# A change to a kernel

A Trainium2 kernel in Tile. Each change is traced through the code before it is run; then its result is given, and at the end why.

## The inputs

From the reference program:

~~~python
D_MODEL = 1024
BATCH = 1
SEQ = 256
DEPTH = 1
HEAD_DIM = 64
HEADS_DIFF = 4
HEADS_MOBA = 8
N_HEADS_TOTAL = HEADS_DIFF + HEADS_MOBA
DIFF_WIDTH = HEADS_DIFF * 2 * HEAD_DIM
MOBA_WIDTH = HEADS_MOBA * HEAD_DIM
MIX_WIDTH = DIFF_WIDTH + MOBA_WIDTH
IN_PROJ_WIDTH = 3 * MIX_WIDTH
DIFF_Q_BLOCK = 128
MOBA_BLOCK = 256
MOBA_TOPK = 3
MOBA_Q_CHUNK = 16
NUM_BUCKETS = 32
MAX_DISTANCE = 2048
N_GROUPS = 4
EXPERTS_PER_GROUP = 8
N_EXPERTS = N_GROUPS * EXPERTS_PER_GROUP
EXPERTS_PER_TOKEN = 2
EXPERT_HIDDEN = 256
DISPATCH_CHUNK = 256
RMS_EPS = 1e-6
NEG_INF = -1e30
DEPTH_2 = 2
N_A = DEPTH_2 // 2
N_B = DEPTH_2 - N_A
EXPAND = 2
D_INNER = EXPAND * D_MODEL
SSM_HEAD_DIM = 64
SSM_HEADS = D_INNER // SSM_HEAD_DIM
HEADS_PER_GROUP = SSM_HEADS // N_GROUPS
D_STATE = 128
CONV_K = 4
CONV_DIM = D_INNER + 2 * N_GROUPS * D_STATE
IN_PROJ_DIM = 2 * D_INNER + 2 * N_GROUPS * D_STATE + SSM_HEADS
CHUNK = 128
DT_MIN = 0.001
DT_MAX = 0.1
SB_HEAD_DIM = 64
SB_BLOCK = 128
def setup_inputs(seed=0):
    out = dict(first_inputs(seed))
    for name, value in second_inputs(seed + 1).items():
        if name != "x":
            out[name + "_2"] = value
    return out
def setup_inputs(seed=0):
    import zlib
    import numpy as np
    out = dict(_drawn_inputs(seed))
    spreads = {}
    factors = {'lambda_q1': 8.0,
     'moba_q_g': 3.306,
     'moba_k_g': 3.092,
     'm_conv_b_2': 6.623,
     'm_D_2': 2.779,
     'kv_norm_2': 4.254,
     'k_norm_2': 8.0,
     's_norm_2': 4.474,
     'q_norm_2': 8.0,
     'ple_norm_2': 6.426}
    for name, (base, spread) in spreads.items():
        noise = np.random.default_rng([zlib.crc32(name.encode()), seed]).standard_normal(out[name].shape)
        drawn = base * np.exp(spread * noise) if base else spread * noise
        out[name] = __import__('jax').numpy.asarray(drawn.astype(out[name].dtype))
    for name, factor in factors.items():
        out[name] = (out[name] * factor).astype(out[name].dtype)
    return out
~~~

## The kernel

This version passes the check below. Parts that the changes do not touch are left out, as marked.

~~~python
import math
from contextlib import ExitStack
from itertools import islice
import concourse.bass as bass
import concourse.tile as tile
from concourse import mybir
from concourse._compat import with_exitstack
F = mybir.dt.float32
R = mybir.dt.float32r
BF = mybir.dt.bfloat16
I32 = mybir.dt.int32
AF = mybir.ActivationFunctionType
OP = mybir.AluOpType
AX = mybir.AxisListType
PSUM = bass.MemoryType.PSUM
DRAM = bass.MemoryType.DRAM
ENG = mybir.EngineType
P = 128
SEQ = 256
D = 1024
# ... lines 21 to 39 left out
W386 = 386
# ... lines 41 to 45 left out
LAG = 2
# ... lines 47 to 55 left out
    live = [[g, n, 0] for g, n in parts]
    while live:
        live.sort(key=lambda a: a[2] / a[1])
# ... lines 59 to 66 left out
        for _ in g:
# ... lines 68 to 71 left out
class Ring:
# ... lines 73 to 75 left out
        self.tiles, self.where, self.issued, self.used, self.ended = {}, {}, 0, 0, 0
    def add(self, name, pool, slots, bufs=None, once=False):
# ... lines 78 to 80 left out
    def fill(self):
        while self.issued < len(self.specs):
# ... lines 83 to 87 left out
            pool, bufs, _ = self.pools[name]
# ... lines 89 to 104 left out
class Halves:
    def __init__(self, tiles):
        self.tiles = tiles
    def __getitem__(self, key):
        k = key[1]
        if isinstance(k, slice):
            return self.tiles[k.start // 4][key[0], :, key[2], key[3]]
        return self.tiles[k // 4][key[0], k % 4, key[2], key[3]]
class Dense:
    def __init__(self, nc, ring, pool, bufs, plan):
        self.nc, self.ring, self.pool, self.bufs, self.plan, self.n = nc, ring, pool, bufs, plan, 0
        self.ready, self.left, self.cur, self.half, self.behind, self.after = [], 0, None, 0, None, None
# ... lines 117 to 119 left out
    def refill(self):
# ... lines 121 to 128 left out
        else:
            wh = self.pool.tile([P, 2, 512], R, name="wh", tag="wh", bufs=self.bufs)
            wl = self.pool.tile([P, 2, 512], R, name="wl", tag="wl", bufs=self.bufs)
# ... lines 132 to 134 left out
        if hi == "a":
            i = nc.scalar.activation(whf, w, AF.Copy)
# ... lines 137 to 140 left out
        if self.pieces:
            for j, early in enumerate(self.pieces):
                i = nc.vector.tensor_tensor(wl[:, j, :], w[:, 512 * j:512 * j + 512], wh[:, j, :].bitcast(F), op=OP.subtract)
                self.after(i, early)
            self.pieces = None
        elif lo == "v":
            i = nc.vector.tensor_tensor(wl.rearrange("p a b -> p (a b)"), w, whf.bitcast(F), op=OP.subtract)
            if self.behind:
                self.after(i, self.behind[1])
        else:
            nc.gpsimd.tensor_tensor(wl.rearrange("p a b -> p (a b)"), w, whf.bitcast(F), op=OP.subtract)
        self.ready.append((wh, wl))
# ... lines 153 to 157 left out
    def pop(self):
        if not self.ready:
            self.refill()
        return self.ready.pop(0)
@with_exitstack
def tile_network(ctx, tc, A, out, dbg=None):
# ... lines 164 to 166 left out
    ringp = ctx.enter_context(tc.tile_pool(name="ringp", bufs=1, reuse_waits="tile"))
    small = ctx.enter_context(tc.tile_pool(name="small", bufs=4))
    phM = ExitStack()
    ringx = phM.enter_context(tc.tile_pool(name="ringx", bufs=1, reuse_waits="tile"))
    psum = ctx.enter_context(tc.tile_pool(name="psum", bufs=1, space=PSUM))
    phP = ExitStack()
    banks = [phP.enter_context(tc.tile_pool(name="banksA", bufs=1, space=PSUM, reuse_waits="tile"))]
    nosync = mybir.DependencyInfo(mybir.DependencyClass.NoSync, mybir.DependencyReason.DATA)
    latest = {}
    def mm(o, lhsT, rhs, **kw):
        i = nc.tensor.matmul(o, lhsT, rhs, **kw)
        key = o.tensor.name
        if key in latest:
            tc.add_manual_dep(i.ins, latest[key], nosync, reason="order within a bank")
        latest[key] = i.ins.name
        return i
    def after(late, early):
        tc.add_manual_dep(late.ins, early.ins.name, nosync, reason="order")
    def ps(tag, bufs, pool=psum):
# ... lines 186 to 193 stand in the diff
        return ps("pv", 1)
    def pool(stack, name, side="left"):
        return stack.enter_context(tc.tile_pool(name=name, bufs=1, side=side, reuse_waits="tile"))
    def dump(name, ap):
        if name in dbg:
            nc.sync.dma_start(dbg[name], ap)
# ... lines 200 to 209 left out
    ident, gcs = idg[:, 0:P], idg[:, P:184]
# ... lines 211 to 214 left out
    moe = [A["wm"][i] for i in range(96)]
    specs = [A["wi"][i] for i in range(12)] + [A["wo"][i] for i in range(4)]
    specs += moe[:36] + [A["pw"][0]] + moe[36:60] + [A["pw"][1]] + moe[60:]
    specs += [A["m1"][i] for i in range(28)]
    specs += [A["pg"][i] for i in range(4)]
    specs += [A["ks"][i] for i in range(16)]
    specs += [A["so"][i] for i in range(4)]
    specs += [A["pg"][4 + i] for i in range(4)]
    ring = Ring(nc, specs, MOE_END)
    first = ringx.tile([P, 2, D], F, name="first", tag="wt", bufs=2)
    u1 = Halves([ringx.tile([P, 4, 2, SEQ], R, name=f"u1{i}", tag="wu", bufs=2) for i in range(2)])
    x_dram = A["x"].rearrange("(t p) d -> p t d", p=P)
    nc.sync.dma_start(x[:, :, 0:512], x_dram[:, :, 0:512])
    nc.scalar.dma_start(idg, A["idg"])
    nc.scalar.dma_start(x[:, :, 512:D], x_dram[:, :, 512:D])
    ring.add("w", ringp, 3, NKEEP)
    nc.sync.dma_start(sm, A["sm"])
    oh = work.tile([33, 384], F, name="oh", tag="wt", bufs=2)
    nc.sync.dma_start(oh, A["oh"])
    lamv = work.tile([P, 4, 64], F, name="lamv", tag="e", bufs=3)
    nc.sync.dma_start(lamv.rearrange("p a b -> p (a b)"),
                      bass.AP(tensor=A["lam"].tensor, offset=A["lam"].offset, ap=[[0, P], [1, 256]]))
    nc.sync.dma_start(cst, A["cst"])
# ... lines 238 to 241 left out
    def keep_warm(n, behind, bank=None):
        pz = bank or ps_tp()
        for _ in range(n):
# ... lines 245 to 259 left out
    waiting = {}
    def feed(t, c, outs, src=None):
        if t == 0:
            waiting[c] = [ps_tp(), ps_tp()]
# ... lines 264 to 266 left out
        for b in range(4):
            i = nc.tensor.transpose(pts[b // 2][:, b % 2 * SEQ + t * P:b % 2 * SEQ + t * P + P],
                                    src[:, b * P:(b + 1) * P], ident)
# ... lines 270 to 272 left out
        for j, dst in outs:
            for b in range(4):
# ... lines 275 to 277 left out
                i = nc.scalar.activation(hi, p2, AF.Copy, scale=gain_of(j, k))
# ... lines 279 to 301 left out
    def nat(dense, xT, groups, evac, bank=ps_dn, by_token=False):
        for group in groups:
            acc = [bank(), bank()]
            for ui, (c, kb) in enumerate(group):
                halves_ = []
                order = ((0, 0), (1, 0), (0, 1), (1, 1)) if by_token else ((0, 0), (0, 1), (1, 0), (1, 1))
                for at, (hf, tok) in enumerate(order):
# ... lines 309 to 322 left out
                    if at % 2:
# ... lines 324 to 326 left out
                        elif at == 3:
                            dense.refill()
                            dense.refill()
    def trans(dense, xT, evac):
        acc = [ps_dn(), ps_dn()]
        for h4 in range(4):
            wh, wl = dense.pop()
            for fp in range(2):
                for k in range(2):
                    kk = 2 * h4 + k
                    for f in range(2):
                        fs = slice((2 * fp + f) * P, (2 * fp + f + 1) * P)
                        o = acc[fp][:, f * SEQ:(f + 1) * SEQ]
                        mm(o, wh[:, k, fs], xT[:, kk, 0, :], start=kk == 0 and f == 0, stop=False, skip_group_check=True)
                        mm(o, wh[:, k, fs], xT[:, kk, 1, :], start=False, stop=False, skip_group_check=True)
                        mm(o, wl[:, k, fs], xT[:, kk, 0, :], start=False, stop=kk == 7, skip_group_check=True)
                    yield
# ... lines 344 to 350 left out
    def head_norm(p, acc, rtok, gain, dst, tok, kb, back=False):
# ... lines 352 to 362 left out
        later.append([1, scaled])
        def turned():
            pt = ps_tp()
            for b in range(4):
                nc.tensor.transpose(pt[:, b * P:(b + 1) * P], sq[:, b * P:(b + 1) * P], ident)
            p4 = pt.rearrange("p (b t) -> p b t", b=4)
            nc.scalar.activation(dst[:, kb:kb + 4, tok * P:(tok + 1) * P], p4[:, :, ::-1] if back else p4, AF.Copy,
                                 scale=gain)
        later.append([DELAY, turned])
    dense = Dense(nc, ring, whl, NHALF - 1, ())
    dense.extra = ringx.tile([P, 2, 2, 512], R, name="whl", tag="wn", bufs=1)
    dense.allow(16)
    keep_warm(START[0], None, ps_pv())
    dense.refill()
    for c in range(2):
        for t in range(2):
            last = feed(t, c, [(0, u1)])
            if c == 0 and START[1 + t]:
                keep_warm(START[1 + t], latest["turned"], ps_pv())
# ... lines 382 to 397 left out
    yT = Halves([q.tile([P, 4, 2, SEQ], R, name=f"yT{i}", tag=f"pp{1 - i}") for i, q in enumerate((ppool, pp0))])
    def proj(names):
        for n in names:
            bank = ps_at if n == "qd" else ps_dn
            if n[0] == "v":
                dst = vd if n == "vd" else vm
                yield from nat(dense, u1, [[(0, 0), (0, 4)]],
                               lambda tok, c, acc: nc.scalar.activation(dst[:, tok, :], acc, AF.Copy, scale=r1[tok]),
                               bank, n == "vm")
            else:
                g = {"qd": gcol[:, 0:1], "kd": S("kg_d"), "qm": gcol[:, 1:2], "km": S("kg_m")}[n]
                yield from nat(dense, u1, [[(0, 0), (0, 4)]],
                               lambda tok, c, acc: head_norm(None, acc, r1[tok], g, qT[n], tok, 0, n[0] == "q"), bank,
# ... lines 411 to 417 stand in the diff
                mm(pa[:, cols], q[rows, blk, qs], k[rows, blk, ks], start=True, stop=True)
        return pas
    def softmax(pa, b):
        e = work.tile([P, 384], F, name="e", tag="e", bufs=3)
        mx = small.tile([P, 2], F, name="mx", tag="mx")
        nc.vector.tensor_tensor_reduce(e[:, 0:P], pa[:, 0:P], b[:, P:SEQ], 1.0, -3e38, OP.add, OP.max, mx[:, 0:1])
        nc.vector.tensor_tensor_reduce(e[:, P:384], pa[:, P:384], b, 1.0, -3e38, OP.add, OP.max, mx[:, 1:2])
        nc.vector.tensor_scalar(mx, mx, -1.0, None, op0=OP.mult)
        sums = small.tile([P, 2], F, name="sums", tag="sums")
        exps.append(nc.scalar.activation(e[:, 0:P], e[:, 0:P], AF.Exp, bias=mx[:, 0:1], accum_out=sums[:, 0:1]))
        nc.scalar.activation(e[:, P:384], e[:, P:384], AF.Exp, bias=mx[:, 1:2], accum_out=sums[:, 1:2])
# ... lines 429 to 434 left out
    def transposed(w):
        pt = ps_tp()
        for b in range(3):
            nc.tensor.transpose(pt[:, b * P:(b + 1) * P], w[:, b * P:(b + 1) * P], ident)
        wt = work.tile([P, 384], F, name="wt", tag="wt", bufs=2)
        nc.scalar.activation(wt, pt[:, 0:384], AF.Copy)
        return wt
    W = {}
    def diff_first(h):
        pas = products(qT["qd"], qT["kd"], h, (0, 1))
        e0, r0 = softmax(pas[0], bias[0][:, h, :])
        yield
        e1, r1_ = softmax(pas[1], bias[0][:, h, :])
# ... lines 448 to 453 left out
    def forward(b, acc):
        two = [yT[:, b, i, slice(0, SEQ)].rearrange("p (t s) -> p t s", t=2) for i in range(2)]
        return two[0], two[1], acc[:, 0:SEQ].rearrange("p (t s) -> p t s", t=2)[:, :, ::-1]
    def diff_second(h):
        wt = transposed(W.pop(h))
        yield
        pv = ps_pv()
        vh = vd[:, :, h * P:(h + 1) * P]
        mm(pv[:, 0:P], wt[:, 0:P], vh[:, 0, :], start=True, stop=True)
        mm(pv[:, P:SEQ], wt[:, P:SEQ], vh[:, 0, :], start=True, stop=False)
        mm(pv[:, P:SEQ], wt[:, SEQ:384], vh[:, 1, :], start=False, stop=True)
        s2 = small.tile([P, 2], F, name="s2", tag="s2")
        o = work.tile([P, SEQ], F, name="o", tag="o", bufs=1)
        nc.scalar.activation(o[:, 0:P], pv[:, 0:P], AF.Square, accum_out=s2[:, 0:1])
        nc.scalar.activation(o[:, P:SEQ], pv[:, P:SEQ], AF.Square, accum_out=s2[:, 1:2])
        r = rsqrt(s2, 2, 1.0 / 128)
        yield
        nc.vector.tensor_tensor(o.rearrange("p (t d) -> p t d", t=2), pv[:, 0:SEQ].rearrange("p (t d) -> p t d", t=2),
                                r[:, :, None].to_broadcast([P, 2, P]), op=OP.mult)
        yield
        yield
        pt = ps_tp()
        for t in range(2):
            nc.tensor.transpose(pt[:, t * P:(t + 1) * P], o[:, t * P:(t + 1) * P], ident)
        yh, yl, yin = forward(h, pt)
        nc.scalar.activation(yh, yin, AF.Copy, scale=gcol[:, 3:4])
        nc.vector.scalar_tensor_tensor(yl, yin, gcol[:, 3:4], yh.bitcast(F), op0=OP.mult, op1=OP.subtract)
    def diff_all():
        for h in range(5):
            if h < 4:
                yield from diff_first(h)
                yield
            if h > 0:
                yield from diff_second(h - 1)
                yield
    def moba_first(h):
# ... lines 490 to 494 left out
        yield
    def pv_pair(pv, wt, i, v):
        rows = slice(64 * i, 64 * i + 64)
        nc.tensor.matmul(pv[rows, 0:SEQ], v[:, 0, :], wt[:, 0:SEQ], start=True, stop=False, skip_group_check=True)
        nc.tensor.matmul(pv[rows, P:SEQ], v[:, 1, :], wt[:, SEQ:384], start=False, stop=True, skip_group_check=True)
    def moba_all():
        pv = None
        for h in range(9):
            if h < 8:
                yield from moba_first(h)
                if h == 3:
                    ring.add("ws", ringx, 1)
            if h > 0:
                j = h - 1
                wt = transposed(W.pop(j))
                yield
                if j % 2 == 0:
                    pv = ps_pv()
                pv_pair(pv, wt, j % 2, vm[:, :, j * 64:(j + 1) * 64])
                if j % 2:
                    b = 4 + j // 2
                    yh, yl, yin = forward(b, pv)
                    nc.scalar.activation(yh, yin, AF.Copy)
                    nc.vector.tensor_tensor(yl, yin, yh.bitcast(F), op=OP.subtract)
# ... lines 519 to 525 stand in the diff
    ldram = dramp.tile([12, 384], F, name="ldram")
    nc.gpsimd.dma_start(ldram, lrow)
    def load_bias(i):
        nc.sync.dma_start(bias[i], bass.AP(tensor=ldram.tensor, offset=ldram.offset + i * 4 * 384,
                                           ap=[[1, P], [384, 4], [1, SEQ]]))
    for i in range(3):
# ... lines 532 to 537 left out
    nc.scalar.activation(le2, ls2, AF.Exp)
    nlam = pers.tile([P, 1], F, name="nlam")
    lam_init = 0.8 - 0.6 * math.exp(-0.3 * 0)
    nc.vector.scalar_tensor_tensor(nlam, le2[:, 1:2], -lam_init, le2[:, 0:1], op0=OP.add, op1=OP.subtract)
# ... lines 542 to 562 left out
    pr = ps_pv()
# ... lines 564 to 567 left out
    nc.scalar.activation(cnt_b, cst[:, CS["le"][0]:CS["one"][1]], AF.Copy)
# ... lines 569 to 571 left out
    def turn(t, c):
        if t == 0:
            waiting[c] = [ps_tp(), ps_tp()]
        for b in range(4):
            nc.tensor.transpose(waiting[c][b // 2][:, b % 2 * SEQ + t * P:b % 2 * SEQ + t * P + P],
                                x[:, t, (4 * c + b) * P:(4 * c + b + 1) * P], ident)
        if t == 0:
            return
        for b2 in range(2):
# ... lines 581 to 584 left out
            else:
                nc.scalar.activation(xTr[:, k:k + 2, :], p2, AF.Copy)
    def logits(t, c):
        for k in range(4 * c, 4 * c + 4):
            mm(lg[:, t, :], xTr[:, k, t * P:(t + 1) * P], rt[:, k, :], start=k + t == 0, stop=k == 7,
               skip_group_check=True)
    for i, _ in enumerate(nat(dense, yT, [[(0, 4)], [(1, 4)]], add_and_square)):
# ... lines 592 to 595 left out
    turn(1, 1)
    logits(1, 0)
    logits(0, 1)
    logits(1, 1)
    dump("x1", x)
    for t in range(2):
# ... lines 602 to 607 stand in the diff
    def ps_gx():
        return ps("gx", 1, banks[0])
    mw = pool(phB, "workB")
    ring.add("pp0", pp0, 1, once=True)
    ring.add("xr", mw, NREST)
    ring.add("xt", ra, 1, once=True)
# ... lines 614 to 622 left out
    for t in range(2):
        nc.vector.scalar_tensor_tensor(ohg[:, t, :], gl[:, t, :], gm[:, t:t + 1], C("rev")[:, 0:4], op0=OP.is_equal,
# ... lines 625 to 627 left out
    nc.vector.tensor_tensor(ohg, rev, gf[:, :, None].to_broadcast([P, 2, 4]), op=OP.is_equal)
# ... lines 629 to 633 left out
    nc.vector.tensor_tensor(gd, gl, gm[:, :, None].to_broadcast([P, 2, 4]), op=OP.subtract)
# ... lines 635 to 639 left out
    before = C("before").rearrange("p (e f) -> p e f", e=8)
    rank = rt_tile([2, 8], "rank")
    mine, other = e8[:, :, :, None].to_broadcast([P, 2, 8, 8]), e8[:, :, None, :].to_broadcast([P, 2, 8, 8])
    nc.vector.tensor_tensor(eq, other, mine, op=OP.is_equal)
# ... lines 644 to 653 left out
    pc = ps_tp()
    mm(pc[:, 0:64], cnt_b[:, 0:P], asg.rearrange("p t e -> p (t e)"), start=True, stop=False, skip_group_check=True)
    mm(pc[:, 32:64], cnt_b[:, P:2 * P], asg[:, 0, :], start=False, stop=True, skip_group_check=True)
    pos = rt_tile([2, 32], "pos")
    nc.vector.tensor_tensor(pos, pc[:, 0:64].rearrange("p (t e) -> p t e", t=2), asg, op=OP.mult)
    def dispatch(g):
        for t in range(2):
            i = nc.vector.tensor_tensor(disp[g][:, t], C("i1")[:, None, :].to_broadcast([P, 4, CAP]),
                                        pos[:, t, 4 * g:4 * g + 4, None].to_broadcast([P, 4, CAP]), op=OP.is_equal)
        return i
    d0 = dispatch(0)
    pn = ps_tp()
    for t in range(2):
        mm(pn[:, 0:32], cnt_b[:, P:2 * P], asg[:, t, :], start=t == 0, stop=t == 1)
# ... lines 668 to 672 left out
    after(nc.vector.tensor_scalar(oh1, rank, 0.0, None, op0=OP.is_equal), d0)
    after(nc.vector.tensor_scalar(oh2, rank, 1.0, None, op0=OP.is_equal), d0)
    wo1, wo2 = rt_tile([2, 8], "wo1"), rt_tile([2, 8], "wo2")
    m1, m2 = rt_tile([2], "m1"), rt_tile([2], "m2")
    after(nc.vector.tensor_reduce(m1, e8, axis=AX.X, op=OP.max), d0)
    nc.vector.tensor_tensor(wo2, e8, oh2, op=OP.mult)
    nc.vector.tensor_reduce(m2, wo2, axis=AX.X, op=OP.add)
    for t in range(2):
        nc.scalar.activation(gd[:, t, :], gd[:, t, :], AF.Exp, scale=r2[t])
# ... lines 682 to 684 left out
    nc.vector.tensor_tensor(dm, m2, m1, op=OP.subtract)
    for t in range(2):
        exps.append(nc.scalar.activation(dm[:, t:t + 1], dm[:, t:t + 1], AF.Exp, scale=r2[t]))
# ... lines 688 to 699 left out
    def overflow():
        flag = nc.values_load(over[0:1, 0:1], min_val=0, max_val=1)
        with tc.If(flag > 0):
            xTr = ra.tile([P, 8, SEQ], F, name="oxTr", tag="xt", bufs=1)
            for t in range(2):
                xn = mw.tile([P, D], F, name="oxn", tag="xg", bufs=1)
                nc.vector.tensor_scalar(xn, x[:, t, :], r2[t], None, op0=OP.mult)
                for k in range(8):
                    pt = ps_tp()
# ... lines 709 to 712 left out
            with tc.For_i(0, 8, 1) as gv:
                for e4 in range(4):
# ... lines 715 to 733 left out
                    for t in range(2):
# ... lines 735 to 738 left out
                        pt = ps_tp()
# ... lines 740 to 750 left out
    def combine_T(g):
# ... lines 752 to 754 left out
        pt = ps_tp()
# ... lines 756 to 759 left out
        sw = small.tile([P, 1], F, name="sw", tag="sw")
        nc.vector.tensor_reduce(sw, pt[:, 0:SEQ], axis=AX.X, op=OP.add)
        return cmb, sw
    def gather(g, j, xg):
# ... lines 764 to 767 left out
        for b in range(4):
            pg_ = pgs[b // cut]
            ks = slice((4 * j + b) * P, (4 * j + b + 1) * P)
# ... lines 771 to 780 left out
    def slot_scale(g):
        pt = ps_tp()
# ... lines 783 to 790 left out
    def load_pT(i):
        pT.append(mw.tile([P, 2, SEQ], F, name="pT", tag="pT", bufs=1))
        nc.gpsimd.dma_start(pT[i], A["pT"][:, i])
    def ple_proj(i):
        pp.append((pp0, ppool)[i].tile([P, 2, D], F, name=f"pp{i}", tag=f"pp{i}"))
        w = ring.take().rearrange("p (k n) -> p k n", k=2)
        for t in range(2):
            for c in range(2):
# ... lines 799 to 801 left out
                nc.scalar.activation(pp[i][:, t, c * 512:(c + 1) * 512], pp_, AF.Copy, scale=0.5)
# ... lines 803 to 805 left out
    nc.gpsimd.dma_start(wdt, A["mdt"])
# ... lines 807 to 814 left out
    def next_xg(g):
        if g == 7:
            return xg
        disp.append(new_disp())
# ... lines 819 to 826 left out
    for g in range(8):
        pgu = ps_pv()
        for k in range(8):
# ... lines 830 to 832 left out
            for e in range(4):
                in_turn(nc.tensor.matmul(pgu[32 * e:32 * e + 32, :], xg[:, k, 32 * e:32 * e + 32],
                                         w[:, e * 512:(e + 1) * 512], start=k == 0, stop=k == 7,
                                         skip_group_check=True, tile_position=(0, 32 * e)))
# ... lines 837 to 843 left out
        cmb, sw = combine_T(g)
        warm(g, 4)
        pt = ps_tp()
        for k in range(2):
            i = nc.tensor.transpose(pt[:, k * P:(k + 1) * P], sl[:, k * P:(k + 1) * P], ident)
# ... lines 849 to 851 left out
        nc.vector.tensor_copy(hT, pt[:, 0:SEQ].rearrange("p (k t) -> p k t", k=2))
        for c in range(2):
            po = ps_tp()
            for k in range(2):
                w = ring.take()
                for e in range(4):
                    in_turn(nc.tensor.matmul(po[32 * e:32 * e + 32, :], hT[:, k, 32 * e:32 * e + 32],
                                             w[:, e * 512:(e + 1) * 512], start=k == 0, stop=k == 1,
                                             skip_group_check=True, tile_position=(0, 32 * e)))
# ... lines 861 to 863 left out
            nc.scalar.activation(oe, po, AF.Copy, scale=sw)
            for t in range(2):
                i = mm(sums_of[t][c], cmb[:, t, :], oe, start=g == 0, stop=g == 7, skip_group_check=True)
# ... lines 867 to 875 left out
        if g == 1:
            latest.clear()
            overflow()
            latest.clear()
            ring.add("xo", ra, 1)
            ring.add("xt", ra, 1)
            xg = next_xg(g)
        if g == 2:
            ple_proj(0)
            load_pT(1)
        if g == 4:
            ple_proj(1)
# ... lines 888 to 893 stand in the diff
    whl = pool(ctx, "whlC")
    dense = Dense(nc, ring, whl, NHALF_C, POOL_HALVES)
    dense.after = after
    dense.allow(len(specs) - ring.used)
    phC, phT = ExitStack(), ExitStack()
    uw = pool(ctx, "halves")
    cw = pool(phC, "workC")
    tw = pool(phT, "tmpC", "right")
    def halves(name):
        return Halves([uw.tile([P, 4, 2, SEQ], R, name=f"{name}{i}", tag=f"u{i}", bufs=1) for i in range(2)])
    u = halves("uC")
    rC = [small.tile([P, 1], F, name="rC", tag="rC") for _ in range(2)]
# ... lines 906 to 909 left out
    for c in range(2):
        xn = [tw.tile([P, 512], F, name="xn", tag="xn", bufs=4) for _ in range(2)]
# ... lines 912 to 915 left out
        dense.refill()
    for _ in range(NHALF_C - 3):
        dense.refill()
    dense.behind = None
    def time_steps():
        wdh = tw.tile([P, 8, 32], R, name="wdh")
# ... lines 922 to 928 stand in the diff
            mm(pdt[H32, 0:SEQ], wdh[:, k, :], u[:, k, 1, :], start=False, stop=False)
            mm(pdt[H32, 0:SEQ], wdl[:, k, :], u[:, k, 0, :], start=False, stop=k == 7)
        dta, dtr, dtu, dtl, dtd = (tw.tile([32, SEQ], F, name=n) for n in ("dta", "dtr", "dtu", "dtl", "dtd"))
        nc.vector.tensor_scalar(dtr, pdt[H32, 0:SEQ], S("dtb")[H32], None, op0=OP.add)
        nc.scalar.activation(dta, dtr, AF.Abs)
        nc.scalar.activation(dta, dta, AF.Exp, scale=-1.0)
        nc.vector.tensor_scalar(dtu, dta, 1.0, None, op0=OP.add)
        nc.scalar.activation(dtl, dtu, AF.Ln)
        nc.vector.scalar_tensor_tensor(dtd, dtu, 1.0, dta, op0=OP.subtract, op1=OP.subtract)
        nc.vector.tensor_tensor(dtl, dtl, dtd, op=OP.subtract)
        nc.vector.scalar_tensor_tensor(dts, dtr, 0.0, dtl, op0=OP.max, op1=OP.add)
        ea = small.tile([32, 1], F, name="ea", tag="ea")
        nc.scalar.activation(ea, S("alog")[H32], AF.Exp)
# ... lines 942 to 944 left out
        def turned():
            pt = ps_tp()
            for t in range(2):
                nc.tensor.transpose(pt[:, 32 * t:32 * t + 32], dts[:, t * P:(t + 1) * P], ident[0:32, 0:32])
                nc.tensor.transpose(pt[:, 64 + 32 * t:96 + 32 * t], acum[:, t * P:(t + 1) * P], ident[0:32, 0:32])
            nc.vector.tensor_copy(dtn, pt[:, 0:64].rearrange("p (t h) -> p t h", t=2))
            nc.vector.tensor_copy(acn, pt[:, 64:128].rearrange("p (t h) -> p t h", t=2))
        later.append([6, turned])
# ... lines 953 to 967 left out
    def conv(blk, dst):
        def evac(fp, acc):
            raw = raws[fp]
            nc.scalar.activation(raw[:, :, 3:3 + SEQ], acc, AF.Copy)
            v = cw.tile([P, 2, SEQ], F, name="cv", tag="cv", bufs=2)
            for f in range(2):
                b = blk + 2 * fp + f
# ... lines 975 to 987 left out
            nc.vector.scalar_tensor_tensor(dst[:, 2 * fp:2 * fp + 2, :], th, 1.0, acc, op0=OP.add, op1=OP.mult)
        return evac
    def xz(g):
        xsT[g] = cw.tile([P, 4, SEQ], F, name="xsT", tag="xsT", bufs=2)
        yield from trans(dense, u, conv(8 + 4 * g, xsT[g]))
        szT[g] = cw.tile([P, 4, SEQ], F, name="szT", tag="szT", bufs=2)
# ... lines 994 to 1000 stand in the diff
        nc.vector.tensor_tensor(cbm, pa[:, 0:384], mask, op=OP.mult)
        yield
        xdt = sw.tile([P, 2, 512], F, name="xdt", tag="xdt", bufs=2)
        for t in range(2):
            pt = ps_tp()
            for b in range(4):
                nc.tensor.transpose(pt[:, b * P:(b + 1) * P], xsT[g][:, b, t * P:(t + 1) * P], ident)
            nc.vector.tensor_tensor(xdt[:, t, :].rearrange("p (h d) -> p h d", h=8),
                                    pt.rearrange("p (h d) -> p h d", h=8),
                                    dtn[:, t, 8 * g:8 * g + 8, None].to_broadcast([P, 8, 64]), op=OP.mult)
            yield
        yT_ = sw.tile([P, 4, 2, SEQ], R, name="yTg", tag="yTg", bufs=2)
        M, eb = {}, {}
        def first(b):
            if b % 2 == 0:
                eb[0] = sw.tile([P, 4, SEQ], F, name="eb", tag="eb", bufs=3)
                nc.sync.dma_start(eb[0], bass.AP(tensor=adram.tensor, offset=adram.offset + (8 * g + 2 * b) * SEQ,
                                                 ap=[[0, P], [SEQ, 4], [1, SEQ]]))
            e = sw.tile([P, 2, 384], F, name="eM", tag="eM", bufs=2)
# ... lines 1020 to 1025 left out
            nc.scalar.activation(e, e, AF.Exp, scale=-1.0)
            nc.vector.tensor_tensor(e, e, cbm[:, None, :].to_broadcast([P, 2, 384]), op=OP.mult)
        sqs = sw.tile([P, SEQ], F, name="sqs", tag="sqs", bufs=2)
        def second(b):
            py = ps_pv()
            for i in range(2):
                j = 2 * b + i
                pv_pair(py, M.pop(j), i, xdt[:, :, j * 64:(j + 1) * 64])
            y = sw.tile([P, SEQ], F, name="y", tag="y", bufs=2)
            nc.vector.scalar_tensor_tensor(y, xsT[g][:, b, :], S("dsk", 4 * g + b), py[:, 0:SEQ], op0=OP.mult, op1=OP.add)
            nc.vector.tensor_tensor(y, y, szT[g][:, b, :], op=OP.mult)
            sq = sw.tile([P, SEQ], F, name="ysq", tag="ysq", bufs=2) if b else sqs
# ... lines 1038 to 1041 left out
            nc.scalar.activation(yT_[:, b, 0, :], y, AF.Copy, scale=yg)
            nc.vector.scalar_tensor_tensor(yT_[:, b, 1, :], y, yg, yT_[:, b, 0, :].bitcast(F), op0=OP.mult,
                                           op1=OP.subtract)
        def sum_up():
            pss = ps_tp()
            for t in range(2):
                mm(pss[:, t:t + 1], sqs[:, t * P:(t + 1) * P], ones_f[:, 0:1], start=True, stop=True)
            rg[g] = rsqrt(pss[:, 0:2], 2, 0.25 / 512)
        for b in range(5):
            if b < 4:
                first(b)
                yield
            if b > 0:
                second(b - 1)
                yield
        later.append([1, sum_up])
        yTg[g] = yT_
        yield
    def m_out(g, then=None):
# ... lines 1061 to 1065 left out
        yield from nat(dense, yTg[g], [[(0, 0)], [(1, 0)]], evac)
# ... lines 1067 to 1069 left out
    sw = pool(phC, "ssdC", "right")
# ... lines 1071 to 1082 left out
    def ple(i, up, sums, then):
        hr = []
        for t in range(2):
            r = small.tile([P, 1], F, name="hr", tag="rC")
            scale_of(t, r, sums, 4 * EPS)
            hr.append(r)
        def evac_part(tok, cs, acc):
            th = dw_.tile([P, 512], F, name="pth", tag="pth", bufs=2)[:, 0:cs.stop - cs.start]
# ... lines 1091 to 1093 left out
        def evac(tok, c, acc):
            evac_part(tok, slice(c * 512, (c + 1) * 512), acc)
            then(tok, c)
        if i == 0:
            yield from nat(dense, up, [[(0, 0), (0, 4)], [(1, 0), (1, 4)]], evac)
            return
        yield from nat(dense, up, [[(0, 0), (0, 4)]], evac)
        ws = []
        for tok, cs in ((0, slice(512, 1024)), (1, slice(512, 768)), (1, slice(768, 1024))):
            acc = ps_dn()[:, 0:cs.stop - cs.start]
            wc = slice(cs.start - 512, cs.stop - 512)
            for hf in range(4):
                if len(ws) <= hf:
                    ws.append(dense.pop())
                wh, wl = ws[hf]
                for k in range(2):
# ... lines 1110 to 1112 left out
                    mm(acc, xh, wh[:, k, wc], start=kk == 0, stop=False)
                    mm(acc, xh, wl[:, k, wc], start=False, stop=False)
                    mm(acc, xl, wh[:, k, wc], start=False, stop=kk == 7)
                tick()
                yield
            evac_part(tok, cs, acc)
            nc.sync.dma_start(out[tok * P:(tok + 1) * P, cs], x[:, tok, cs])
    def junk():
        return dw_.tile([P, 512], F, name="junk", tag="junk", bufs=1)
    phD = ExitStack()
    dw_ = pool(phD, "workD")
    uk = dw_.tile([P, 8, 2, SEQ], R, name="uk", tag="uk", bufs=1)
# ... lines 1125 to 1136 stand in the diff
        squares(tok, c, junk(), sums_k)
    run(ple(0, up, sums, to_stick))
    ph0.close()
    dump("h2", x)
    rk = [small.tile([P, 1], F, name="rk", tag="rk") for t in range(2)]
    for t in range(2):
        scale_of(t, rk[t], sums_k)
    rkh = []
    for t in range(2):
        r = small.tile([P, 1], F, name="rkh", tag="rk")
        nc.vector.tensor_scalar(r, rk[t], 0.5, None, op0=OP.mult)
        rkh.append(r)
    sd = pool(phD, "stick", "right")
    kT = dw_.tile([P, 8, SEQ], F, name="kT")
    qT2 = dw_.tile([P, 8, SEQ], F, name="qT2")
    v = dw_.tile([P, 2, D], F, name="v")
    sgT = dw_.tile([P, 8, SEQ], F, name="sgT")
    rrow = dw_.tile([P, SEQ], F, name="rrow")
    pt = ps_tp()
    for t in range(2):
        diag = dw_.tile([P, P], F, name="diag", tag="diag", bufs=2)
        nc.vector.tensor_scalar(diag, ident, rkh[t], None, op0=OP.mult)
        mm(pt[:, t * P:(t + 1) * P], ones_f, diag, start=True, stop=True)
    nc.scalar.activation(rrow, pt[:, 0:SEQ], AF.Copy)
    oT = halves("oT")
    def kchunk(c):
        yield from nat(dense, uk, [[(0, 0), (0, 4)]],
                       lambda tok, _, acc: head_norm(dw_, acc, rk[tok], S("kg_s"), kT, tok, 4 * c), ps_dn, c > 0)
    def qchunk(c):
        yield from nat(dense, us, [[(0, 0), (0, 4)]],
                       lambda tok, _, acc: head_norm(dw_, acc, rk[tok], gcol[:, 2:3], qT2, tok, 4 * c),
                       ps_dn if c else ps_at, c > 0)
    def vchunk(c):
        yield from nat(dense, uk, [[(0, 0), (0, 4)]],
                       lambda tok, _, acc: nc.scalar.activation(v[:, tok, c * 512:(c + 1) * 512], acc, AF.Copy,
                                                                scale=rk[tok]), ps_dn, c > 0)
    last_tanh = []
    def gchunk(c):
        def evac(fp, acc):
            gt = sgT[:, 4 * c + 2 * fp:4 * c + 2 * fp + 2, :]
            nc.vector.tensor_tensor(gt, acc, rrow[:, None, :].to_broadcast([P, 2, SEQ]), op=OP.mult)
            th = dw_.tile([P, 2, SEQ], F, name="gth", tag="pth", bufs=2)
            last_tanh.append(nc.scalar.activation(th, gt, AF.Tanh))
            nc.vector.scalar_tensor_tensor(gt, th, 1.0, gt, op0=OP.add, op1=OP.mult)
        yield from trans(dense, us, evac)
    WS = {}
# ... lines 1183 to 1237 stand in the diff
        tc.add_manual_dep(tables.ins, i.ins.name, nosync, reason="tables")
    rest = seq(kchunk(1), qchunk(1), vchunk(1), nat(dense, oT, [[(0, 0)], [(1, 0)]], add_into_x))
    merge((islice(rest, CUT), CUT), (stick(0), 20))
    merge((rest, 64 - CUT), (stick(1), 20))
    up1 = dw_.tile([P, 8, 2, SEQ], R, name="up1", tag="uk", bufs=1)
    sums = new_sums()
# ... lines 1244 to 1247 left out
    run(nat(dense, oT, [[(0, 4)], [(1, 4)]], to_ple1))
    dump("h3", x)
    def store(tok, c):
        cs = slice(c * 512, (c + 1) * 512)
# ... lines 1252 to 1255 left out
def _constants():
# ... lines 1257 to 1288 left out
    return {"cst": c, "mneg": m, "scm": s, "oh": oh}
def _layouts(a):
# ... lines 1291 to 1298 left out
    L = {"x": a["x"][0], **_constants()}
# ... lines 1300 to 1317 left out
    L["ks"] = cat([kv[0], si[0], si[2], si[3], kv[2], kv[1], si[1], kv[3]])
    L["so"] = rows_first(a["s_out_2"][0])
    cols = [a["norm1_g"][0], a["kv_norm_2"], a["s_norm_2"][0], a["ple_norm_2"][0], a["ple_norm_2"][1],
            a["norm2_g"][0], a["m_norm_2"][0]]
    L["idg"] = cat([np.eye(P, dtype=np.float32)] + [g.reshape(8, P).T for g in cols], axis=1)
# ... lines 1323 to 1343 left out
def _build(L, debug=()):
    import concourse.bacc as bacc
    nc = bacc.Bacc("TRN2", target_bir_lowering=False, num_devices=1)
    A = {n: nc.dram_tensor(f"in_{n}", v.shape, F, kind="ExternalInput").ap() for n, v in L.items()}
# ... lines 1348 to 1354 left out
def kernel(**inputs):
    import numpy as np
    from concourse.bass_utils import run_bass_kernel_spmd
    L = _layouts({n: np.asarray(v) for n, v in inputs.items()})
# ... lines 1359 to 1361 left out
~~~

## The check

Each version is built for the chip and then run in the instruction-level simulator with its race detector on. The run must end, and the outputs must be finite and agree with the reference within bounds. A version can fail by a data race, a semaphore race, a deadlock, NaN or inf, wrong values, a read of memory that it has not written, or a refusal by the build. The simulator fills memory that was never written with NaN and refuses most reads of bytes that still belong to an earlier tile. Tile gives a tile its slot at its first write; tiles of one tag take their slots in the order in which the code first writes them, while other ready work may be reordered; a deadlock over slots is found when the kernel is built.

## Change 1, to the kernel above

~~~diff
--- before.py
+++ after.py
@@ -186,8 +186,15 @@
         return pool.tile([P, 512], F, name=tag, tag=tag, bufs=bufs)
     def ps_dn():
         return ps("dn", 3, banks[0])
+    halves_at = []
+    def ps_pair():
+        halves_at.clear()
+        return banks[0].tile([P, 2, 512], F, name="at", tag="at", bufs=1)
     def ps_at():
-        return ps("at", 2, banks[0])
+        if not halves_at:
+            t = ps_pair()
+            halves_at.extend((t[:, 1, :], t[:, 0, :]))
+        return halves_at.pop()
     def ps_tp():
         return ps("tp", 2)
     def ps_pv():
@@ -411,7 +418,8 @@
                                n == "qm")
     exps, pairs = [], []
     def products(q, k, blk, both):
-        pas = [ps_at() for _ in both]
+        pair = ps_pair()
+        pas = [pair[:, i, :] for i in both]
         for cols, qs, ks in ((slice(0, P), slice(0, P), slice(0, P)), (slice(P, 384), slice(P, SEQ), slice(0, SEQ))):
             for pa, i in zip(pas, both):
                 rows = slice(64 * i, 64 * i + 64)
@@ -519,7 +527,7 @@
                 yield
     run(proj(["kd"]))
     dramp = phA.enter_context(tc.tile_pool(name="dramA", bufs=1, space=DRAM))
-    pl = ps_at()
+    pl = ps_pair()[:, 0, :]
     mm(pl[0:12, 0:384], sm[0:33, SM["rb"][0]:SM["rb"][1]], oh, start=True, stop=True)
     lrow = work.tile([12, 384], F, name="lrow", tag="wt", bufs=2)
     nc.scalar.activation(lrow, pl[0:12, 0:384], AF.Copy)
@@ -602,6 +610,7 @@
         scale_of(t, r2[t], sums)
     phR.close()
     phP.close()
+    halves_at.clear()
     phP = ExitStack()
     banks[0] = phP.enter_context(tc.tile_pool(name="banksB", bufs=1, space=PSUM, reuse_waits="tile"))
     sums_of = [[ps(f"acc{t}{c}", 1, banks[0]) for c in range(2)] for t in range(2)]
@@ -888,6 +897,7 @@
     phB.close()
     phM.close()
     phP.close()
+    halves_at.clear()
     phP = ExitStack()
     banks[0] = phP.enter_context(tc.tile_pool(name="banksC", bufs=1, space=PSUM, reuse_waits="tile"))
     dump("x2", x)
@@ -922,7 +932,7 @@
         wdl = tw.tile([P, 8, 32], R, name="wdl")
         nc.vector.tensor_copy(wdh, wdt)
         nc.vector.tensor_tensor(wdl, wdt, wdh.bitcast(F), op=OP.subtract)
-        pdt = ps_at()
+        pdt = ps_pair()[:, 0, :]
         H32 = slice(0, 32)
         for k in range(8):
             mm(pdt[H32, 0:SEQ], wdh[:, k, :], u[:, k, 0, :], start=k == 0, stop=False)
@@ -994,7 +1004,7 @@
         yield from trans(dense, u, gate_z(szT[g]))
     mask = cst[:, CS["le"][0]:CS["le2"][1]]
     def ssd(g):
-        pa = ps_at()
+        pa = ps_pair()[:, 0, :]
         mm(pa[:, 0:SEQ], BT[:, g, 0:P], CT[:, g, :], start=True, stop=True)
         mm(pa[:, SEQ:384], BT[:, g, P:SEQ], CT[:, g, P:SEQ], start=True, stop=True)
         cbm = sw.tile([P, 384], F, name="cbm", tag="cbm", bufs=2)
@@ -1125,12 +1135,14 @@
     us = dw_.tile([P, 8, 2, SEQ], R, name="us")
     mneg = dw_.tile([P, W386], F, name="mneg", tag="junk", bufs=1)
     nc.sync.dma_start(mneg, A["mneg"])
-    scm = dw_.tile([P, W386], F, name="scm")
-    nc.sync.dma_start(scm, A["scm"])
-    ident_r = dw_.tile([P, P], R, name="ident_r")
-    nc.vector.tensor_copy(ident_r, ident)
-    mneg_r = dw_.tile([P, W386], R, name="mneg_r")
-    nc.vector.tensor_copy(mneg_r, mneg)
+    ones_s = dw_.tile([P, W386], F, name="ones_s", tag="pth", bufs=2)
+    nc.sync.dma_start(ones_s, A["scm"])
+    valid = dw_.tile([P, W386], F, name="valid")
+    nc.vector.tensor_scalar(valid, mneg, 0.0, None, op0=OP.is_equal)
+    anew = dw_.tile([P, 384], F, name="anew")
+    for to, at, n in ((0, 0, P), (P, 129, SEQ)):
+        nc.vector.tensor_tensor(anew[:, to:to + n], valid[:, at + 1:at + 1 + n], valid[:, at:at + n], op=OP.subtract)
+        nc.vector.tensor_tensor(anew[:, to:to + n], anew[:, to:to + n], ones_s[:, at:at + n], op=OP.add)
     sums_k = new_sums()
     def to_stick(tok, c):
         feed(tok, c, [(1, uk), (2, us)])
@@ -1183,55 +1195,57 @@
     def act(*a, **kw):
         i = nc.scalar.activation(*a, **kw)
         tc.add_manual_dep(i.ins, tables.ins.name, nosync, reason="tables")
-    def stick_first(h):
-        rows, blk = slice(64 * (h % 2), 64 * (h % 2) + 64), h // 2
-        pa = ps_at()
-        mm(pa[:, 0:W386], ident_r, mneg_r, start=True, stop=False, skip_group_check=True)
-        mm(pa[:, 0:P], qT2[rows, blk, 0:P], kT[rows, blk, 0:P], start=False, stop=False, skip_group_check=True)
-        mm(pa[:, 129:385], qT2[rows, blk, P:SEQ], kT[rows, blk, :], start=False, stop=True, skip_group_check=True)
-        z = pa[:, 0:W386]
-        e = sd.tile([P, W386], F, name="se", tag="se", bufs=2)
+    def stick_products(b):
+        pair = ps_pair()
+        for cols, qs, ks in ((slice(0, P), slice(0, P), slice(0, P)), (slice(P, 384), slice(P, SEQ), slice(0, SEQ))):
+            for i in range(2):
+                rows = slice(64 * i, 64 * i + 64)
+                mm(pair[:, i, cols], qT2[rows, b, qs], kT[rows, b, ks], start=True, stop=True, skip_group_check=True)
+        return pair
+    def stick_weights(h, z):
+        e = sd.tile([P, 384], F, name="se", tag="se", bufs=2)
         act(e, z, AF.Abs)
         act(e, e, AF.Exp, scale=-1.0)
         act(e, e, AF.Ln, bias=1.0)
-        sp = sd.tile([P, W386], F, name="sp", tag="sp", bufs=2)
+        sp = sd.tile([P, 384], F, name="sp", tag="sp", bufs=2)
         nc.vector.scalar_tensor_tensor(sp, z, 0.0, e, op0=OP.max, op1=OP.add)
-        w = sd.tile([P, W386], F, name="swt_", tag="sw", bufs=LAG + 1)
-        nc.vector.scalar_tensor_tensor(w, z, 0.0, e, op0=OP.min, op1=OP.subtract)
-        cum = sd.tile([P, W386], F, name="cum", tag="cum", bufs=2)
-        nc.vector.tensor_tensor_scan(cum[:, ::-1], scm[:, ::-1], sp[:, ::-1], 0.0, op0=OP.mult, op1=OP.add)
-        nc.vector.tensor_tensor(w[:, 0:385], w[:, 0:385], cum[:, 1:386], op=OP.subtract)
-        act(w[:, 0:385], w[:, 0:385], AF.Exp)
+        cum = sd.tile([P, 384], F, name="cum", tag="cum", bufs=2)
+        nc.vector.tensor_tensor_scan(cum[:, ::-1], anew[:, ::-1], sp[:, ::-1], 0.0, op0=OP.mult, op1=OP.add)
+        w = sd.tile([P, 384], F, name="swt_", tag="sw", bufs=4)
+        nc.vector.tensor_tensor(w, z, cum, op=OP.subtract)
+        act(w, w, AF.Exp)
+        for at in (0, SEQ):
+            nc.gpsimd.tensor_tensor(w[:, at:at + P], w[:, at:at + P], valid[:, 0:P], op=OP.mult)
         WS[h] = w
     def stick(c):
-        wts = []
-        for h in range(8 * c, 8 * c + 8 + LAG):
-            if h < 8 * c + 8:
-                stick_first(h)
+        for b in range(4 * c, 4 * c + 5):
+            if b < 4 * c + 4:
+                pair = stick_products(b)
+                for i in range(2):
+                    stick_weights(2 * b + i, pair[:, i, 0:384])
+                    yield
+            if b > 4 * c:
+                j = b - 1
+                wts = []
+                for i in range(2):
+                    w = WS.pop(2 * j + i)
+                    pt = ps_tp()
+                    for k in range(3):
+                        nc.tensor.transpose(pt[:, k * P:(k + 1) * P], w[:, k * P:(k + 1) * P], ident)
+                    wts.append(sd.tile([P, 384], F, name="swt", tag="swt", bufs=3))
+                    nc.scalar.activation(wts[-1], pt[:, 0:384], AF.Copy)
+                    yield
+                pv = ps_pv()
+                for part in range(2):
+                    cols, keys = ((slice(0, SEQ), slice(0, SEQ)), (slice(P, SEQ), slice(SEQ, 384)))[part]
+                    for i in range(2):
+                        mm(pv[64 * i:64 * i + 64, cols], v[:, part, (2 * j + i) * 64:(2 * j + i + 1) * 64],
+                           wts[i][:, keys], start=part == 0, stop=part == 1, skip_group_check=True)
+                o = sd.tile([P, SEQ], F, name="so", tag="so", bufs=2)
+                nc.vector.tensor_tensor(o, pv[:, 0:SEQ], sgT[:, j, :], op=OP.mult)
+                nc.scalar.activation(oT[:, j, 0, :], o, AF.Copy)
+                nc.vector.tensor_tensor(oT[:, j, 1, :], o, oT[:, j, 0, :].bitcast(F), op=OP.subtract)
                 yield
-            if h >= 8 * c + LAG:
-                j = h - LAG
-                w = WS.pop(j)
-                pt = ps_tp()
-                for b, at in enumerate((0, 129, 129 + P)):
-                    nc.tensor.transpose(pt[:, b * P:(b + 1) * P], w[:, at:at + P], ident)
-                wts.append(sd.tile([P, 384], F, name="swt", tag="swt", bufs=3))
-                nc.scalar.activation(wts[-1], pt[:, 0:384], AF.Copy)
-                yield
-                if j % 2:
-                    b = j // 2
-                    pv = ps_pv()
-                    for part in range(2):
-                        cols, keys = ((slice(0, SEQ), slice(0, SEQ)), (slice(P, SEQ), slice(SEQ, 384)))[part]
-                        for i in range(2):
-                            nc.tensor.matmul(pv[64 * i:64 * i + 64, cols], v[:, part, (j - 1 + i) * 64:(j + i) * 64],
-                                             wts[i][:, keys], start=part == 0, stop=part == 1, skip_group_check=True)
-                    wts = []
-                    o = sd.tile([P, SEQ], F, name="so", tag="so", bufs=2)
-                    nc.vector.tensor_tensor(o, pv[:, 0:SEQ], sgT[:, b, :], op=OP.mult)
-                    nc.scalar.activation(oT[:, b, 0, :], o, AF.Copy)
-                    nc.vector.tensor_tensor(oT[:, b, 1, :], o, oT[:, b, 0, :].bitcast(F), op=OP.subtract)
-                    yield
     run(kchunk(0), qchunk(0), gchunk(0), gchunk(1), vchunk(0))
     tables = nc.scalar.preload_act_table_set("natural_log_exp_and_others")
     for i in last_tanh:
~~~

### Trace

1. The hunks in order.
 - `ps_pair` makes one PSUM tile `[P, 2, 512]` fp32, tag "at", bufs=1. `ps_at` hands out its halves through `halves_at`.
 - `products` takes both halves of one pair, indexed by `both`.
 - `pl`, `pdt` and `ssd`'s `pa` become half 0 of a fresh pair.
 - `halves_at.clear()` follows two `phP.close()` calls.
 - The constants `scm`, `ident_r`, `mneg_r` go. `ones_s` (tag "pth"), `valid` and `anew` come.
 - `stick_first` becomes `stick_products` plus `stick_weights`. Widths fall from 386 to 384, tag "sw" has 4 buffers, the mask is a GpSimd multiply, and `stick` walks pairs of heads.

2. PSUM space. One pair is 2 × 512 × 4 = 4096 B per partition, two banks, against two one-bank "at" slots before. With dn 3, tp 2 and pv 1, the sum is 3 + 2 + 2 + 1 = 8 banks, as before. Each half is exactly one 2 KiB bank, and the widest matmul output is `cols` P:384, inside it. No output crosses a bank.

3. Do `ps_at` halves go stale? `extend((t[:, 1, :], t[:, 0, :]))` followed by `pop()` gives half 0, then half 1. The printed users that remain go through `nat`: `acc = [bank(), bank()]` takes both at once, so the list is empty afterwards. `ps_pair` starts with `halves_at.clear()`, so a half of an older tile cannot be paired later. When the bank pool closes, the two `clear()` lines drop any remainder. No use of a closed pool's tile is visible.

4. Can bufs=1 deadlock? In `diff_first` both softmaxes read the pair before the next trip's `products`. In `ssd`, `pa` is read by `cbm` before the first yield. `pdt` is read by `dtr` in the same call. `pl` is copied to `lrow` at once. The release of each pair then depends only on earlier code. The body of `moba_first` is left out; its products would previously also have drawn on the same two banks. On what is printed, no pair's release needs a later pair.

5. Row tiles in one bank. The PSUM page of the Trainium skill warns that TensorE writes from different row tiles into one bank collide. In `stick_products`, i=0 has `rows` 0:64 and writes `pair[:, 0, cols]`; i=1 has rows 64:128 and writes `pair[:, 1, cols]`. Each bank receives one row tile. `products` has the same mapping through `pair[:, i, :]`. A pair's successor waits for the tile's release, so an earlier row tile is not in flight there either. That suspicion ends at the index `i`.

6. Written bits. Each bank takes 0:128 with `start=True, stop=True`, then 128:384 with the same flags. The second start clears bits only, and the data of 0:128 stays, since nothing adds to it. Reads are `pair[:, i, 0:384]`, all written; the former separators at 128 and 385 are no longer read.

7. New constants. `mneg` is loaded by DMA, then `valid` is `mneg == 0` over 386 columns, all written. `ones_s` is 386 columns in a "pth" slot (512 wide), read by two adds and free afterwards, before `ple`'s "pth" tiles come. `mneg` in "junk" is last read by `valid`, before `junk()` is written in `to_stick`. For (0,0,128), `anew[0:128]` reads valid 1..128 and 0..127; for (128,129,256), `anew[128:384]` reads valid 130..385 and 129..384. Maximum index 385 is in bounds, and `anew` is filled completely.

8. Contents of the mask. `_constants` is left out. The old code still constrains it: `w[:, 127]` subtracted `cum[:, 128]`, which had to be zero, so `scm[128]` was 0 and the separator's `mneg` strongly negative; likewise 385. Thus valid is 0 at 128 and 385. Valid keys carry mneg 0 and are a prefix of each row's keys. `ones_s` is read at 0..127 and 129..384, never at the separators; a further zero inside a segment would have broken the old sum, so ones there fits.

9. Run the scan. It goes from column 383 down. Take the second block, p=5, with strict masking: the last valid key is 132. Invalid columns have `anew` = 0 − 0 + 1 = 1 and accumulate finite sums. At key 132, `anew` = 0 − 1 + 1 = 0, so `cum = sp` there. Below it, 1 − 1 + 1 = 1. At p=0 the last valid key is 127, column 255: valid[257]=0, valid[256]=1, giving a reset. With an inclusive mask the reset moves one column.

10. Does the second block leak into the first? Column 127 has factor valid[128] − valid[127] + 1. If 127 is valid, the factor is 0. Otherwise the state leaks through invalid columns and is zeroed at the first valid one. First-block row 0 under a strict mask has no reset at all; its weights are all multiplied by zero. The leak never reaches a kept weight.

11. Algebra. The old exponent was min(z,0) − ln(1+e^−|z|) − exclusive sum, which is z − sp − exclusive sum. The new one is `z - cum` with an inclusive sum, which is the same. For invalid columns cum ≥ sp ≥ z, since every added term is nonnegative, so Exp stays at about 1 or less and 0 × w is 0, not NaN. Rounding is a few units in the last place of cum, and weights with cum far above z vanish.

12. Mask placement. `for at in (0, SEQ)` multiplies columns 0:128 and 256:384, the two diagonal triangles, by `valid[:, 0:P]`. Columns 128:256 are old keys for the second query block, all valid. The transposes by k give blocks (q0,k0), (q1,k0), (q1,k1). `part` 0 uses 0:256 into columns 0:256; part 1 uses 256:384 into 128:256. That agrees with `v[:, part]`.

13. Operand legality. The GpSimd multiply has `w` and `valid` in SBUF. `sp` and `w` on VectorE each read one PSUM tensor, z. The pv matmuls write 64-partition groups at 0 and 64, so each group's start clears only its own quadrants; part 1 adds where part 0 set bits. Moving them to `mm` only adds order in code direction.

14. Slots in `stick`. b=0 makes w0, w1; b=1 makes w2, w3, four live, fitting `bufs=4`; then w0, w1 are transposed and b=2 reuses those slots. Last trip b=4 only drains w6, w7. "swt" needs two per trip with three slots. Yields are 8 + 4 × 3 = 20, matching `(stick(0), 20)`. Stick's pairs are not contested in `rest`: `kchunk(1)`, `qchunk(1)` and `vchunk(1)` use `ps_dn`.

15. Space in SBUF. The changed tags of "stick" go from 9 × 1568 = 14112 B to 10 × 1536 = 15360 B, +1248; the changed tiles of "workD" from 3648 to 3104 B, −544. Net growth is about 0.7 KiB, and the total cannot be formed from the printed lines.

16. Weighing. No printed line gives a race, an unwritten read or a wrong index. The riskiest new access is the scan over unmasked `sp`, closed by `anew` being 0 at the last valid column together with the `valid` multiply. Remaining doubts are the small SBUF growth and the unseen `moba_first`. The forecast is that it should pass.

Verdict before the run: it passes the check (chance of passing: 83 in 100).

### Result

The version passed the check. It also gave the right result on a Trainium2 chip.

## Why change 1 passed

A near version deadlocked:

~~~text
DeadlockException: Deadlock detected!
Tile at_313 (needed by I-320, InstMatmult from kernel.py::177) is waiting for a slot of tag 'at' (without tag= or offset=, a tile's tag is its name) of pool 'banksA' (bufs=1); all of that tag's slots are held by at_292.
Tile wh_326 (needed by I-328, InstActivation from kernel.py::136) is waiting for a slot of tag 'wh' (without tag= or offset=, a tile's tag is its name) of pool 'whlA' (bufs=2); all of that tag's slots are held by wh_238, wh_286.
Tile w14_330 (needed by I-331, InstDMACopy from kernel.py::91) is waiting for a slot of tag 'w' of pool 'ringp' (bufs=4); all of that tag's slots are held by w12_224, w13_256, w3_108, w9_158.
[cut]
~~~

From that version to this one:

~~~diff
--- before.py
+++ after.py
@@ -528,5 +528,5 @@
     run(proj(["kd"]))
     dramp = phA.enter_context(tc.tile_pool(name="dramA", bufs=1, space=DRAM))
-    pl = ps_at()
+    pl = ps_pair()[:, 0, :]
     mm(pl[0:12, 0:384], sm[0:33, SM["rb"][0]:SM["rb"][1]], oh, start=True, stop=True)
     lrow = work.tile([12, 384], F, name="lrow", tag="wt", bufs=2)
@@ -933,5 +933,5 @@
         nc.vector.tensor_copy(wdh, wdt)
         nc.vector.tensor_tensor(wdl, wdt, wdh.bitcast(F), op=OP.subtract)
-        pdt = ps_at()
+        pdt = ps_pair()[:, 0, :]
         H32 = slice(0, 32)
         for k in range(8):
@@ -1005,5 +1005,5 @@
     mask = cst[:, CS["le"][0]:CS["le2"][1]]
     def ssd(g):
-        pa = ps_at()
+        pa = ps_pair()[:, 0, :]
         mm(pa[:, 0:SEQ], BT[:, g, 0:P], CT[:, g, :], start=True, stop=True)
         mm(pa[:, SEQ:384], BT[:, g, P:SEQ], CT[:, g, P:SEQ], start=True, stop=True)
~~~

The easiest place to break is a lone `ps_at()`. Its first call makes a two-bank tile and returns half 0, so half 1 stays in `halves_at`. In the near version `pl = ps_at()` leaves such a half. The next `nat` with `bank=ps_at`, for `qd`, then builds `acc = [bank(), bank()]` from half 1 of the old pair and half 0 of a new one.

Tag "at" has `bufs=1`. The new pair needs the old pair's slot, while the old half is released only after its evacuation. The matmuls of the two accumulators interleave over the same weight halves, so the first likely cannot finish alone: it needs further `wh` tiles while the held ones still await the second. The message fits: `at_313`, needed by `InstMatmult` I-320, waits in `banksA` for a slot held by `at_292`. That `at_292` is `pl`'s tile and `at_313` the `qd` pair is likely; the message does not name their sites. The wait on `wh` likely closes the cycle, and the wait on `w` is likely the stalled weight stream behind it.

`pl = ps_pair()[:, 0, :]` clears `halves_at` and puts nothing back, so the next `nat` gets both halves of one tile. The deciding rule comes from the code and the message. The kernel before the change allowed a lone `ps_at()`, because each call made its own one-bank tile with two slots. The passing version also gave the right result on a chip.

The trace in hindsight. The forecast was right. Step 3 decided the allocation question, with the sound reason that the remaining `nat` users take two halves.

Step 3 is false in "so a half of an older tile cannot be paired later": the near version has the same `halves_at.clear()` in `ps_pair`, yet `ps_at` can pop an old half before that call. The protection is that `pl`, `pdt` and `ssd`'s `pa` no longer leave one.

Step 8 is false in "likewise 385" for `scm`: the scan starts there from 0.0, so `scm[385]` is not determined; nothing depends on it.

Step 2 is false in "the widest matmul output is `cols` P:384": the matmul into `pl` writes columns 0:384, which is wider, and `nat`'s matmuls fill all 512 columns of a half; each still fits one 512-column half, so no output crosses a bank.

Step 4 guessed at the left-out `moba_first`, and step 8 at `_constants`. The pass settles the space doubt of step 15 and the build's doubt about `moba_first`.

To carry over. When one-bank tiles become halves of a shared one-slot tile, find each caller that takes an odd number of halves, and follow the leftover into the next caller that needs two at once.
